# A change to a kernel

A Trainium2 kernel in Tile. Each change is traced through the code before it is run; then its result is given, and at the end why.

## The inputs

From the reference program:

~~~python
D_MODEL = 1024
BATCH = 1
SEQ = 1024
DEPTH = 2
CHUNK = 64
Q_BLOCK = 128
N_MIXERS = 2
HEAD_DIM = 128
N_MEM = 256
MEM_HEADS = 4
MEM_WIDTH = MEM_HEADS * HEAD_DIM
MIX_WIDTH = 2 * D_MODEL
CONV_WIDTH = MIX_WIDTH - MEM_WIDTH
CONV_KERNEL = 31
ATT_HEADS = (MIX_WIDTH - MEM_WIDTH) // HEAD_DIM
ATT_WIDTH = ATT_HEADS * HEAD_DIM
IDX_HEADS = 8
IDX_DIM = 64
TOPK_MAX = 256
ALPHA = (2 * DEPTH) ** 0.25
BETA = (8 * DEPTH) ** -0.25
LN_EPS = 1e-5
NEG = -1e30
A_SIZES = (2 * CONV_WIDTH, MEM_WIDTH, MIX_WIDTH)
B_SIZES = (ATT_WIDTH, HEAD_DIM, HEAD_DIM, IDX_HEADS * IDX_DIM, IDX_DIM, IDX_HEADS, MEM_WIDTH, MIX_WIDTH)
A_IN = sum(A_SIZES)
B_IN = sum(B_SIZES)
kernel_name = "hybrid_conformer_conv_dsa_memory_deepnorm"
_drawn_inputs = setup_inputs
def setup_inputs(seed: int = 0) -> dict:
    key = jax.random.key(seed)
    ks = jax.random.split(key, 24)
    n_a = (DEPTH + 1) // 2
    n_b = DEPTH // 2
    nrm = lambda k, shape, s: jax.random.normal(k, shape, jnp.float32) * s
    return {
        "x": nrm(ks[0], (BATCH, SEQ, D_MODEL), 1.0),
        "mem": nrm(ks[1], (BATCH, N_MEM, D_MODEL), 1.0),
        "mem_ln_g": 1.0 + nrm(ks[2], (D_MODEL,), 0.05),
        "mem_ln_b": nrm(ks[3], (D_MODEL,), 0.01),
        "a_w_in": nrm(ks[4], (n_a, D_MODEL, A_IN), D_MODEL ** -0.5),
        "a_conv_w": nrm(ks[5], (n_a, CONV_KERNEL, CONV_WIDTH), CONV_KERNEL ** -0.5),
        "a_conv_b": nrm(ks[6], (n_a, CONV_WIDTH), 0.01),
        "a_ln_g": 1.0 + nrm(ks[7], (n_a, CONV_WIDTH), 0.05),
        "a_ln_b": nrm(ks[8], (n_a, CONV_WIDTH), 0.01),
        "a_w_mkv": nrm(ks[9], (n_a, D_MODEL, 2 * MEM_WIDTH), D_MODEL ** -0.5),
        "a_w_out": nrm(ks[10], (n_a, MIX_WIDTH, D_MODEL), BETA * MIX_WIDTH ** -0.5),
        "a_post_g": 1.0 + nrm(ks[11], (n_a, D_MODEL), 0.05),
        "a_post_b": nrm(ks[12], (n_a, D_MODEL), 0.01),
        "b_w_in": nrm(ks[13], (n_b, D_MODEL, B_IN), D_MODEL ** -0.5),
        "b_w_mkv": nrm(ks[14], (n_b, D_MODEL, 2 * MEM_WIDTH), D_MODEL ** -0.5),
        "b_w_out": nrm(ks[15], (n_b, MIX_WIDTH, D_MODEL), BETA * MIX_WIDTH ** -0.5),
        "b_post_g": 1.0 + nrm(ks[16], (n_b, D_MODEL), 0.05),
        "b_post_b": nrm(ks[17], (n_b, D_MODEL), 0.01),
    }
def setup_inputs(seed=0):
    import zlib
    import numpy as np
    out = dict(_drawn_inputs(seed))
    spreads = {}
    factors = {'mem': 3.37,
     'mem_ln_g': 8.0,
     'mem_ln_b': 8.0,
     'a_conv_b': 8.0,
     'a_ln_g': 5.429,
     'a_ln_b': 23.798,
     'a_w_mkv': 3.966,
     'a_post_b': 4.281,
     'b_w_mkv': 5.126,
     'b_post_b': 5.761}
    for name, (base, spread) in spreads.items():
        noise = np.random.default_rng([zlib.crc32(name.encode()), seed]).standard_normal(out[name].shape)
        drawn = base * np.exp(spread * noise) if base else spread * noise
        out[name] = __import__('jax').numpy.asarray(drawn.astype(out[name].dtype))
    for name, factor in factors.items():
        out[name] = (out[name] * factor).astype(out[name].dtype)
    return out
~~~

## The kernel

This version passes the check below.

~~~python
import math
from contextlib import ExitStack
import concourse.bass as bass
import concourse.tile as tile
from concourse import mybir
from concourse.masks import make_identity
from concourse._compat import with_exitstack
F32 = mybir.dt.float32
F32R = mybir.dt.float32r
I32 = mybir.dt.int32
BF16 = mybir.dt.bfloat16
AF = mybir.ActivationFunctionType
OP = mybir.AluOpType
AX = mybir.AxisListType
PSUM = bass.MemoryType.PSUM
P = 128
T = 1024
D = 1024
KD = D // P
NMEM = 256
CONV_CH = 1536
NCONV = CONV_CH // P
TAPS = 31
MEM_HEADS = 4
ATT_HEADS = 12
IDX_HEADS = 8
IDX_DIM = 64
TOPK = 256
NB = T // P
ALPHA = 4 ** 0.25
LN_EPS = 1e-5
SCALE = P ** -0.5
BIG = 3.0e33
NEG = -1e30
A_QM = 3072
A_GATE = 3584
B_K = 1536
B_V = 1664
B_QI = 1792
B_KI = 2304
B_QM = 2376
B_GATE = 2888
SLOPES = [2.0 ** -(i + 1) for i in range(8)] + [2.0 ** -((2 * i + 1) / 2) for i in range(4)]
@with_exitstack
def trunk(ctx, tc, x, mem, mem_g, mem_b, a_w_in, conv_w, conv_b, ln_g, ln_b,
          a_w_mkv, a_w_out, a_pg, a_pb, b_w_in, b_w_mkv, b_w_out, b_pg, b_pb, out, dbg=None):
    nc = tc.nc
    dbg = dbg or {}
    def pool(name, side="left", **kw):
        return tc.tile_pool(name=name, bufs=1, side=side, reuse_waits="tile", **kw)
    const = ctx.enter_context(tc.tile_pool(name="const", bufs=1))
    xt = ctx.enter_context(tc.tile_pool(name="xt", bufs=1))
    wp = ctx.enter_context(tc.tile_pool(name="wp", bufs=1))
    small = ctx.enter_context(tc.tile_pool(name="small", bufs=4))
    ps = ctx.enter_context(tc.tile_pool(name="ps", bufs=1, space=PSUM))
    def low(n):
        return tc.high_priority(offset=-n)
    ident = const.tile([P, P], F32, name="ident")
    make_identity(nc, ident)
    ones = const.tile([P, P], F32, name="ones")
    nc.gpsimd.memset(ones, 1.0)
    eps = const.tile([P, 1], F32, name="eps")
    nc.gpsimd.memset(eps, LN_EPS)
    NR = TAPS + 5
    chan = const.tile([P, NCONV, NR], F32, name="chan")
    xhi = xt.tile([P, KD, T], F32R, name="xhi")
    xlo = xt.tile([P, KD, T], F32R, name="xlo")
    cnt = [0]
    def uid():
        cnt[0] += 1
        return cnt[0]
    def psum():
        return ps.tile([P, 512], F32, tag="pj", bufs=2, name=f"pj{uid()}")
    def psum_t():
        return ps.tile([P, 512], F32, tag="pt", bufs=2, name=f"pt{uid()}")
    def split_w(src3, shape):
        n = uid()
        raw = wp.tile(shape, F32, tag="wraw", bufs=4, name=f"wr{n}")
        nc.sync.dma_start(raw, src3)
        hi = wp.tile(shape, F32R, tag="whi", bufs=6, name=f"wh{n}")
        lo = wp.tile(shape, F32R, tag="wlo", bufs=6, name=f"wl{n}")
        nc.scalar.activation(hi, raw, AF.Copy)
        nc.gpsimd.tensor_tensor(lo, raw, hi.bitcast(F32), op=OP.subtract)
        return hi, lo
    def load_cols(w, c0, n=P):
        res = []
        for g in range(2):
            res.append(split_w(w[g * 512:(g + 1) * 512, c0:c0 + n].rearrange("(k p) c -> p k c", p=P), [P, 4, n]))
        return res
    def project(pieces, mhi, mlo, c0, n, o):
        for k in range(KD):
            hi, lo = pieces[k // 4]
            wh, wl = hi[:, k % 4, :], lo[:, k % 4, :]
            xh, xl = mhi[:, k, c0:c0 + n], mlo[:, k, c0:c0 + n]
            nc.tensor.matmul(o, wh, xh, start=(k == 0), stop=False)
            nc.tensor.matmul(o, wh, xl, start=False, stop=False)
            nc.tensor.matmul(o, wl, xh, start=False, stop=(k == KD - 1))
    def split_ps(hi, lo, src):
        nc.scalar.activation(hi, src, AF.Copy)
        nc.vector.tensor_tensor(lo, src, hi.bitcast(F32), op=OP.subtract)
    def split_sb(hi, lo, src):
        nc.scalar.activation(hi, src, AF.Copy)
        nc.gpsimd.tensor_tensor(lo, src, hi.bitcast(F32), op=OP.subtract)
    def ln_stats(src):
        n = uid()
        st = small.tile([P, 2, 6], F32, tag="bnst", name=f"bnst{n}")
        for i in range(2):
            nc.vector.bn_stats(st[:, i, :], src[:, i * 512:(i + 1) * 512])
        mv = small.tile([P, 2], F32, tag="bnmv", name=f"bnmv{n}")
        nc.vector.bn_aggr(mv, st)
        rs = small.tile([P, 1], F32, tag="bnrs", name=f"bnrs{n}")
        nc.scalar.activation(rs, mv[:, 1:2], AF.Sqrt, bias=eps)
        nc.vector.reciprocal(rs, rs)
        nb = small.tile([P, 1], F32, tag="bnnb", name=f"bnnb{n}")
        nc.vector.tensor_scalar(nb, mv[:, 0:1], rs, -1.0, op0=OP.mult, op1=OP.mult)
        return rs, nb
    def layer_norm(dst, src, g, b):
        rs, nb = ln_stats(src)
        nc.scalar.activation(dst, src, AF.Identity, bias=nb, scale=rs)
        nc.gpsimd.tensor_tensor(dst, dst, g, op=OP.mult)
        nc.vector.tensor_tensor(dst, dst, b, op=OP.add)
    def transpose_in(src, hi, lo, t, f=None):
        for g in range(2):
            o = psum_t()
            for j in range(4):
                k = 4 * g + j
                nc.tensor.transpose(o[:, j * P:(j + 1) * P], src[:, k * P:(k + 1) * P], ident)
            dh, dl = hi[:, 4 * g:4 * g + 4, t * P:(t + 1) * P], lo[:, 4 * g:4 * g + 4, t * P:(t + 1) * P]
            split_ps(dh, dl, o.rearrange("p (a b) -> p a b", a=4))
    def dram(name):
        return tc.dram_tile([P, T], F32, name=name)
    SC = {}
    with ExitStack() as actx:
        convp = actx.enter_context(pool("convp"))
        c_sh = convp.tile([P, T], F32, name="c_sh")
        sumd = convp.tile([P, T], F32, name="sumd")
        sumsq = convp.tile([P, T], F32, name="sumsq")
        def co_tile(name):
            return convp.tile([P, T], F32, tag="co", bufs=4, name=name)
        hctx = ExitStack()
        hp = hctx.enter_context(pool("hp"))
        psb = hctx.enter_context(pool("psb", space=PSUM))
        mctx = ExitStack()
        am = mctx.enter_context(pool("am", side="right"))
        for t in range(NB):
            xn = hp.tile([P, T], F32, tag="h", bufs=4, name=f"xn{t}")
            nc.sync.dma_start(xn, x[t * P:(t + 1) * P, :])
            transpose_in(xn, xhi, xlo, t)
        rows = [am.tile([NR, n], F32, tag="sg", bufs=2, name=f"rows{i}") for i, n in enumerate((T, 512))]
        with tc.high_priority(offset=300):
            nc.gpsimd.memset(rows[1][32:, :], 0.0)
            for i, sl in enumerate((slice(0, T), slice(T, CONV_CH))):
                nc.scalar.dma_start(rows[i][:TAPS, :], conv_w[:, sl])
                for j, v in enumerate((conv_b, ln_g, ln_b)):
                    nc.scalar.dma_start(rows[i][TAPS + j:TAPS + j + 1, :], v[sl].unsqueeze(0))
            for j, v in enumerate((mem_g, mem_b)):
                nc.scalar.dma_start(rows[0][TAPS + 3 + j:TAPS + 4 + j, :], v.unsqueeze(0))
        co = psum()
        cv = co[:, :NCONV * NR].rearrange("p (a b) -> p a b", a=NCONV)
        for i in range(NCONV):
            nc.tensor.transpose(cv[:, i, :], rows[i // 8][:, (i % 8) * P:(i % 8 + 1) * P], ident[:NR, :NR])
        nc.vector.tensor_copy(chan, cv)
        mhi = am.tile([P, KD, NMEM], F32R, name="mhi")
        mlo = am.tile([P, KD, NMEM], F32R, name="mlo")
        def mem_prep():
            mn = []
            for t in range(2):
                mt = am.tile([P, T], F32, tag="sg", bufs=2, name=f"mt{t}")
                nc.sync.dma_start(mt, mem[t * P:(t + 1) * P, :])
                rs, nb = ln_stats(mt)
                nc.scalar.activation(mt, mt, AF.Identity, bias=nb, scale=rs)
                mn.append(mt)
            for g in range(4):
                o = psum()
                ov = o.rearrange("p (a b) -> p a b", a=2)
                mf = am.tile([P, 2, NMEM], F32, tag="mp", bufs=1, name=f"mf{g}")
                for j in range(2):
                    k = 2 * g + j
                    for t in range(2):
                        nc.tensor.transpose(ov[:, j, t * P:(t + 1) * P], mn[t][:, k * P:(k + 1) * P], ident)
                    nc.vector.tensor_scalar(mf[:, j, :], ov[:, j, :], chan[:, k, TAPS + 3:TAPS + 4],
                                            chan[:, k, TAPS + 4:TAPS + 5], op0=OP.mult, op1=OP.add)
                split_sb(mhi[:, 2 * g:2 * g + 2, :], mlo[:, 2 * g:2 * g + 2, :], mf)
        def mem_kv(w, h, kv=None, raw=None):
            pc = load_cols(w, h * P)
            o = psum()
            project(pc, mhi, mlo, 0, NMEM, o[:, :NMEM])
            if raw is None:
                split_ps(kv[:, 0:256], kv[:, 512:768], o[:, :NMEM])
            else:
                nc.scalar.activation(raw[:, 0:256], o[:, :NMEM], AF.Copy)
            pc = load_cols(w, 512 + h * P)
            o = psum()
            project(pc, mhi, mlo, 0, NMEM, o[:, :NMEM])
            vt = am.tile([P, NMEM], F32, tag="vt", bufs=1, name=f"vt{uid()}")
            nc.scalar.activation(vt, o[:, :NMEM], AF.Copy)
            o = psum()
            for j in range(2):
                nc.tensor.transpose(o[:, j * P:(j + 1) * P], vt[:, j * P:(j + 1) * P], ident)
            if raw is None:
                split_ps(kv[:, 256:512], kv[:, 768:1024], o[:, :NMEM])
            else:
                nc.scalar.activation(raw[:, 256:512], o[:, :NMEM], AF.Copy)
        def silu_gate(pl, w, c0, dst):
            pc = load_cols(w, c0)
            for hf in range(2):
                o = psum()
                project(pc, xhi, xlo, hf * 512, 512, o)
                nc.scalar.activation(dst[:, hf * 512:(hf + 1) * 512], o, AF.Silu)
        def mem_attn(pl, w_in, qcol, gcol, h, kv, y):
            n = uid()
            sg = pl.tile([P, T], F32, tag="sg", bufs=2, name=f"msg{n}")
            silu_gate(pl, w_in, gcol + CONV_CH + h * P, sg)
            pc = load_cols(w_in, qcol + h * P)
            qh = pl.tile([P, T], F32R, tag="mqh", bufs=1, name=f"mqh{n}")
            ql = pl.tile([P, T], F32R, tag="mql", bufs=1, name=f"mql{n}")
            for hf in range(2):
                o = psum()
                project(pc, xhi, xlo, hf * 512, 512, o)
                split_ps(qh[:, hf * 512:(hf + 1) * 512], ql[:, hf * 512:(hf + 1) * 512], o)
            kh, vh, kl, vl = (kv[:, i * 256:(i + 1) * 256] for i in range(4))
            for hf in range(2):
                pn = pl.tile([P, 4, NMEM], F32, tag="mp", bufs=1, name=f"mp{n}_{hf}")
                mx = small.tile([P, 4], F32, tag="mx", name=f"mx{n}_{hf}")
                sm = small.tile([P, 4], F32, tag="sm", name=f"sm{n}_{hf}")
                for jj in range(2):
                    o = psum_t()
                    ov = o.rearrange("p (a b) -> p a b", a=2)
                    for j in range(2):
                        b = hf * 4 + jj * 2 + j
                        qs = slice(b * P, (b + 1) * P)
                        nc.tensor.matmul(ov[:, j, :], qh[:, qs], kh, start=True, stop=False)
                        nc.tensor.matmul(ov[:, j, :], qh[:, qs], kl, start=False, stop=False)
                        nc.tensor.matmul(ov[:, j, :], ql[:, qs], kh, start=False, stop=True)
                    ms = mx[:, jj * 2:jj * 2 + 2]
                    nc.vector.tensor_reduce(ms, ov, axis=AX.X, op=OP.max)
                    nc.vector.tensor_scalar(ms, ms, -SCALE, None, op0=OP.mult)
                    for j in range(2):
                        i = jj * 2 + j
                        nc.scalar.activation(pn[:, i, :], ov[:, j, :], AF.Exp, bias=mx[:, i:i + 1], scale=SCALE,
                                             accum_out=sm[:, i:i + 1])
                nc.vector.reciprocal(sm, sm)
                for i in range(4):
                    nc.gpsimd.tensor_scalar(pn[:, i, :], pn[:, i, :], sm[:, i:i + 1], 1.0, op0=OP.mult, op1=OP.mult)
                ph = pl.tile([P, 2, 512], F32R, tag="mph", bufs=1, name=f"mph{n}_{hf}")
                plo = pl.tile([P, 2, 512], F32R, tag="mpl", bufs=1, name=f"mpl{n}_{hf}")
                for k in range(2):
                    o = psum_t()
                    for i in range(4):
                        nc.tensor.transpose(o[:, i * P:(i + 1) * P], pn[:, i, k * P:(k + 1) * P], ident)
                    split_ps(ph[:, k, :], plo[:, k, :], o)
                o = psum_t()
                for k in range(2):
                    vs = slice(k * P, (k + 1) * P)
                    nc.tensor.matmul(o, vh[:, vs], ph[:, k, :], start=(k == 0), stop=False)
                    nc.tensor.matmul(o, vh[:, vs], plo[:, k, :], start=False, stop=False)
                    nc.tensor.matmul(o, vl[:, vs], ph[:, k, :], start=False, stop=(k == 1))
                hs = slice(hf * 512, (hf + 1) * 512)
                nc.vector.tensor_tensor(y[:, hs], o, sg[:, hs], op=OP.mult)
        def u_pair(i):
            h = hp.tile([P, T], F32, tag="h", bufs=4, name=f"h{i}")
            pg = load_cols(a_w_in, CONV_CH + i * P)
            pa = load_cols(a_w_in, i * P)
            for hf in range(2):
                og = psum()
                project(pg, xhi, xlo, hf * 512, 512, og)
                sig = hp.tile([P, 512], F32, tag="sig", bufs=2, name=f"sig{i}_{hf}")
                nc.scalar.activation(sig, og, AF.Sigmoid)
                oa = psum()
                project(pa, xhi, xlo, hf * 512, 512, oa)
                nc.vector.tensor_tensor(h[:, hf * 512:(hf + 1) * 512], oa, sig, op=OP.mult)
            return h
        conv_out = [None] * NCONV
        d_dram = [None] * NCONV
        def conv_pair(hs, i0):
            accs = []
            for i, h in zip((i0, i0 + 1), hs):
                acc = psb.tile([P, T], F32, tag="acc", bufs=2, name=f"acc{i}")
                nc.scalar.activation(acc, h, AF.Identity, bias=chan[:, i, TAPS:TAPS + 1], scale=chan[:, i, TAPS - 1:TAPS])
                accs.append(acc)
            for s in range(TAPS - 1, 0, -1):
                for i, h, acc in zip((i0, i0 + 1), hs, accs):
                    w = chan[:, i, TAPS - 1 - s:TAPS - s]
                    if s > 1:
                        dst = acc
                    else:
                        conv_out[i] = dst = co_tile(f"co{i}")
                        nc.scalar.activation(dst[:, 0:1], acc[:, 0:1], AF.Copy)
                    nc.vector.scalar_tensor_tensor(dst[:, s:], h[:, :T - s], w, acc[:, s:], op0=OP.mult, op1=OP.add)
            for i in (i0, i0 + 1):
                conv_stat(i)
        def conv_stat(i):
            d = conv_out[i]
            if i == 0:
                for hf in range(2):
                    o = psum()
                    nc.tensor.matmul(o, ones, d[:, hf * 512:(hf + 1) * 512], start=True, stop=True)
                    nc.scalar.activation(c_sh[:, hf * 512:(hf + 1) * 512], o, AF.Copy, scale=1.0 / P)
            nc.gpsimd.tensor_tensor(d, d, c_sh, op=OP.subtract)
            if i == 0:
                nc.scalar.activation(sumd, d, AF.Copy)
                nc.scalar.activation(sumsq, d, AF.Square)
            else:
                sq = hp.tile([P, T], F32, tag="sq", bufs=1, name=f"sq{i}")
                nc.scalar.activation(sq, d, AF.Square)
                nc.gpsimd.tensor_tensor(sumd, sumd, d, op=OP.add)
                nc.gpsimd.tensor_tensor(sumsq, sumsq, sq, op=OP.add)
            if i < NCONV - 4:
                d_dram[i] = dram(f"d_dram{i}")
                nc.sync.dma_start(d_dram[i], d)
        ymem_dram = [dram(f"yma{h}") for h in range(MEM_HEADS)]
        gate_dram = [dram(f"ga{i}") for i in range(NCONV)]
        kvb_dram = [dram(f"kvb{h}") for h in range(MEM_HEADS)]
        def head_a(h):
            kv = am.tile([P, T], F32R, tag="kv", bufs=1, name=f"kva{h}")
            mem_kv(a_w_mkv, h, kv=kv)
            y = am.tile([P, T], F32, tag="y", bufs=1, name=f"ya{h}")
            mem_attn(am, a_w_in, A_QM, A_GATE, h, kv, y)
            nc.sync.dma_start(ymem_dram[h], y)
        def kv_b(h):
            kr = am.tile([P, 512], F32, tag="mp", bufs=1, name=f"kvr{h}")
            mem_kv(b_w_mkv, h, raw=kr)
            nc.sync.dma_start(kvb_dram[h][:, :512], kr)
        def gate_a(i):
            sg = am.tile([P, T], F32, tag="sg", bufs=2, name=f"ga{i}")
            silu_gate(am, a_w_in, A_GATE + i * P, sg)
            nc.sync.dma_start(gate_dram[i], sg)
        def u_conv(i):
            hs = [u_pair(i), u_pair(i + 1)]
            with low(50000):
                conv_pair(hs, i)
        u_conv(0)
        u_conv(2)
        mem_prep()
        gate_a(0)
        u_conv(4)
        head_a(0)
        u_conv(6)
        head_a(1)
        u_conv(8)
        head_a(2)
        u_conv(10)
        head_a(3)
        for i in range(1, NCONV):
            gate_a(i)
        for h in range(MEM_HEADS):
            kv_b(h)
        mctx.close()
        if "A1" in dbg:
            for i in range(NCONV):
                if d_dram[i] is not None:
                    continue
                nc.sync.dma_start(out[i * 64:i * 64 + 64, :], conv_out[i][:64])
            return
        octx = ExitStack()
        ao = octx.enter_context(pool("ao", side="right"))
        acc = [ao.tile([P, T], F32, name=f"accA{t}") for t in range(NB)]
        def out_group(w_out, k0, yh, yl, acc, t_order, first=None, after=None):
            wts, cur = None, None
            for (hf, t) in t_order:
                if hf != cur:
                    cur = hf
                    wts = [split_w(w_out[(k0 + k) * P:(k0 + k + 1) * P, hf * 512:(hf + 1) * 512], [P, 512])
                           for k in range(4)]
                o = psum()
                tsl = slice(t * P, (t + 1) * P)
                for k in range(4):
                    wh, wl = wts[k]
                    nc.tensor.matmul(o, yh[:, k, tsl], wh, start=(k == 0), stop=False)
                    nc.tensor.matmul(o, yh[:, k, tsl], wl, start=False, stop=False)
                    nc.tensor.matmul(o, yl[:, k, tsl], wh, start=False, stop=(k == 3))
                a = acc[t][:, hf * 512:(hf + 1) * 512]
                if first is not None:
                    xr = first(t, hf)
                    nc.vector.scalar_tensor_tensor(a, xr, ALPHA, o, op0=OP.mult, op1=OP.add)
                else:
                    nc.vector.tensor_tensor(a, o, a, op=OP.add)
                if after is not None:
                    after(t, hf)
        half_major = [(hf, t) for hf in range(2) for t in range(NB)]
        last_order = [(hf, q * 4 + t) for q in range(2) for hf in range(2) for t in range(4)]
        def load_y(pl, src, dh, dl):
            raw = pl.tile([P, T], F32, tag="gt", bufs=2, name=f"yraw{uid()}")
            nc.sync.dma_start(raw, src)
            split_sb(dh, dl, raw)
        for h in range(MEM_HEADS):
            load_y(ao, ymem_dram[h], xhi[:, h, :], xlo[:, h, :])
        def xres(t, hf):
            xr = ao.tile([P, 512], F32, tag="xr", bufs=2, name=f"xr{t}_{hf}")
            nc.sync.dma_start(xr, x[t * P:(t + 1) * P, hf * 512:(hf + 1) * 512])
            return xr
        stp = psum_t()
        for t in range(NB):
            nc.tensor.matmul(stp[:, t:t + 1], sumd[:, t * P:(t + 1) * P], ones[:, 0:1], start=True, stop=True)
            nc.tensor.matmul(stp[:, 8 + t:9 + t], sumsq[:, t * P:(t + 1) * P], ones[:, 0:1], start=True, stop=True)
        stv = small.tile([P, 16], F32, name="stv")
        nc.vector.tensor_scalar(stv, stp[:, :16], 1.0 / CONV_CH, None, op0=OP.mult)
        m2 = small.tile([P, 8], F32, name="m2")
        nc.vector.tensor_tensor(m2, stv[:, 0:8], stv[:, 0:8], op=OP.mult)
        nc.vector.tensor_tensor(stv[:, 8:16], stv[:, 8:16], m2, op=OP.subtract)
        nc.scalar.activation(stv[:, 8:16], stv[:, 8:16], AF.Sqrt, bias=eps)
        nc.vector.reciprocal(stv[:, 8:16], stv[:, 8:16])
        bc = [sumd, sumsq]
        for q in range(2):
            for g in range(2):
                dgt = ao.tile([P, 4, P], F32, tag="xr", bufs=2, name=f"dg{q}_{g}")
                o = psum_t()
                for j in range(4):
                    t = q * 8 + g * 4 + j
                    nc.vector.tensor_scalar(dgt[:, j, :], ident, stv[:, t:t + 1], None, op0=OP.mult)
                nc.tensor.matmul(o, ones, dgt.rearrange("p a b -> p (a b)"), start=True, stop=True)
                nc.scalar.activation(bc[q][:, g * 512:(g + 1) * 512], o, AF.Copy)
        mean_b, rstd_b = bc
        out_group(a_w_out, 12, xhi[:, 0:4, :], xlo[:, 0:4, :], acc, half_major, first=xres)
        def conv_y(i, dh, dl):
            if d_dram[i] is not None:
                d = co_tile(f"dr{i}")
                nc.sync.dma_start(d, d_dram[i])
            else:
                d = conv_out[i]
            gt = ao.tile([P, T], F32, tag="gt", bufs=2, name=f"gt{i}")
            nc.sync.dma_start(gt, gate_dram[i])
            nc.vector.tensor_tensor(d, d, mean_b, op=OP.subtract)
            nc.vector.tensor_tensor(d, d, rstd_b, op=OP.mult)
            nc.scalar.activation(d, d, AF.Silu, bias=chan[:, i, TAPS + 2:TAPS + 3], scale=chan[:, i, TAPS + 1:TAPS + 2])
            nc.vector.tensor_tensor(d, d, gt, op=OP.mult)
            split_sb(dh, dl, d)
        hctx.close()
        yy = octx.enter_context(pool("yy"))
        yhi = yy.tile([P, 4, T], F32R, name="yhi")
        ylo = yy.tile([P, 4, T], F32R, name="ylo")
        groups = [([8, 9, 10, 11], xhi[:, 4:8, :], xlo[:, 4:8, :]), ([0, 1, 2, 3], xhi[:, 0:4, :], xlo[:, 0:4, :]),
                  ([4, 5, 6, 7], yhi, ylo)]
        for ids, yh, yl in groups[:2]:
            for j, i in enumerate(ids):
                conv_y(i, yh[:, j, :], yl[:, j, :])
            out_group(a_w_out, ids[0], yh, yl, acc, half_major)
        ids, yh, yl = groups[2]
        for j, i in enumerate(ids):
            conv_y(i, yh[:, j, :], yl[:, j, :])
        pgt, pbt = co_tile("pgt"), co_tile("pbt")
        nc.sync.dma_start(pgt, a_pg.partition_broadcast(P))
        nc.sync.dma_start(pbt, a_pb.partition_broadcast(P))
        x1_dram = [dram(f"x1_{t}") for t in range(NB)]
        done = [0] * NB
        def finish_a(t, hf):
            done[t] += 1
            if done[t] < 2:
                return
            z = co_tile(f"x1n{t}")
            layer_norm(z, acc[t], pgt, pbt)
            nc.sync.dma_start(x1_dram[t], z)
            transpose_in(z, xhi, xlo, t)
            if "A2" in dbg:
                nc.sync.dma_start(out[t * P:(t + 1) * P, :], z)
        out_group(a_w_out, ids[0], yh, yl, acc, last_order, after=finish_a)
        octx.close()
    if "A2" in dbg:
        return
    with ExitStack() as bctx:
        bs = bctx.enter_context(pool("bs"))
        slots = [bs.tile([P, T], F32, name=f"xs{i}") for i in range(5)]
        where = {2: (0, 0), 4: (0, 384), 3: (1, 0), 0: (1, 512), 1: (1, 640), 5: (2, 0), 6: (3, 0), 7: (4, 0)}
        def nk(b):
            return (b + 1) * P
        def parts(b):
            n = nk(b)
            return [(0, n)] if n <= 512 else [(0, n // 2), (n // 2, n // 2)]
        def xs(b):
            i, c = where[b]
            return slots[i][:, c:c + nk(b)]
        def in_parts(ap, b):
            return ap.rearrange("p (a c) -> p a c", a=len(parts(b)))
        kh = bs.tile([P, T], F32R, name="kh")
        kl = bs.tile([P, T], F32R, name="kl")
        vh = bs.tile([P, NB, P], F32R, name="vh")
        vl = bs.tile([P, NB, P], F32R, name="vl")
        tau = bs.tile([P, 6], F32, name="tau")
        gate_d = [dram(f"gb{i}") for i in range(ATT_HEADS)]
        yb_d = [dram(f"yb{i}") for i in range(ATT_HEADS + MEM_HEADS)]
        psS_ctx = ExitStack()
        psS = psS_ctx.enter_context(pool("psS", space=PSUM))
        def psum_s():
            return psS.tile([P, 2, 512], F32, tag="S", bufs=2, name=f"S{uid()}")
        with ExitStack() as ictx:
            bi = ictx.enter_context(pool("bi"))
            NQ = T - 2 * P
            kf = bi.tile([P, T], F32, name="kf")
            wt = bi.tile([P, T], F32, name="wt")
            khh = bi.tile([P, T], F32R, name="khh")
            kll = bi.tile([P, T], F32R, name="kll")
            win = bi.tile([P, 6, IDX_HEADS], F32, name="win")
            pc = load_cols(b_w_in, B_KI, IDX_DIM + IDX_HEADS)
            for hf in range(2):
                hs = slice(hf * 512, (hf + 1) * 512)
                o = psum()
                project(pc, xhi, xlo, hf * 512, 512, o[:IDX_DIM + IDX_HEADS, :])
                nc.scalar.activation(kf[:IDX_DIM, hs], o[:IDX_DIM, :], AF.Copy)
                nc.scalar.activation(wt[64:72, hs], o[64:72, :], AF.Copy)
                nc.sync.dma_start(kf[64:128, hs], kf[0:64, hs])
                nc.scalar.activation(khh[:, hs], kf[:, hs], AF.Copy)
                nc.vector.tensor_tensor(kll[:, hs], kf[:, hs], khh[:, hs].bitcast(F32), op=OP.subtract)
            qs = []
            for i in range(4):
                pc = load_cols(b_w_in, B_QI + i * P)
                qf = bi.tile([P, NQ], F32, tag="qf", bufs=2, name=f"qf{i}")
                for c, n in ((0, 512), (512, 256)):
                    o = psum()
                    project(pc, xhi, xlo, 2 * P + c, n, o[:, :n])
                    nc.scalar.activation(qf[:, c:c + n], o[:, :n], AF.Copy)
                qw = bi.tile([P, NQ], F32, tag="qw", bufs=1, name=f"qw{i}")
                nc.sync.dma_start(qw[0:64, :], qf[64:128, :])
                nc.sync.dma_start(qw[64:128, :], qf[0:64, :])
                hw = bi.tile([P, NQ], F32R, tag="hw", bufs=1, name=f"hw{i}")
                nc.scalar.activation(hw, qw, AF.Copy)
                for e in range(2):
                    t = bi.tile([P, NQ], F32R, name=f"qs{2 * i + e}")
                    a, z = slice(64 * e, 64 * e + 64), slice(64 - 64 * e, 128 - 64 * e)
                    nc.scalar.activation(t[a, :], qf[a, :], AF.Copy)
                    nc.vector.tensor_tensor(t[z, :], qw[z, :], hw[z, :].bitcast(F32), op=OP.subtract)
                    qs.append((t, a))
            o = psum()
            ov = o[:, :6 * IDX_HEADS].rearrange("p (a b) -> p a b", a=6)
            for b in range(2, NB):
                nc.tensor.transpose(ov[:, b - 2, :], wt[64:72, b * P:(b + 1) * P], ident[64:72, 64:72])
            nc.vector.tensor_copy(win, ov)
            for b in range(2, NB):
                n = nk(b)
                blk = slice((b - 2) * P, (b - 1) * P)
                pt = parts(b)
                for h in range(IDX_HEADS):
                    t, a = qs[h]
                    S = psum_s()
                    for i, (c, m) in enumerate(pt):
                        nc.tensor.matmul(S[:, i, :m], t[:, blk], khh[:, c:c + m], start=True, stop=False)
                        nc.tensor.matmul(S[:, i, :m], t[a, blk], kll[a, c:c + m], start=False, stop=True)
                    r = bi.tile([P, T], F32, tag="relu", bufs=2, name=f"relu{b}_{h}")
                    nc.scalar.activation(in_parts(r[:, :n], b), S[:, :len(pt), :pt[0][1]], AF.Relu)
                    w = win[:, b - 2, h:h + 1]
                    if h == 0:
                        nc.vector.tensor_scalar(xs(b), r[:, :n], w, None, op0=OP.mult)
                    else:
                        nc.vector.scalar_tensor_tensor(xs(b), r[:, :n], w, xs(b), op0=OP.mult, op1=OP.add)
                nc.gpsimd.memset(xs(b)[0:64, n - 64:n], NEG)
            pc = load_cols(b_w_in, B_K)
            for hf in range(2):
                hs = slice(hf * 512, (hf + 1) * 512)
                o = psum()
                project(pc, xhi, xlo, hf * 512, 512, o)
                split_ps(kh[:, hs], kl[:, hs], o)
            pc = load_cols(b_w_in, B_V)
            vt = bi.tile([P, T], F32, name="vt")
            for hf in range(2):
                o = psum()
                project(pc, xhi, xlo, hf * 512, 512, o)
                nc.scalar.activation(vt[:, hf * 512:(hf + 1) * 512], o, AF.Copy)
            for hf in range(2):
                o = psum()
                for j in range(4):
                    k = hf * 4 + j
                    nc.tensor.transpose(o[:, j * P:(j + 1) * P], vt[:, k * P:(k + 1) * P], ident)
                split_ps(vh[:, hf * 4:hf * 4 + 4, :], vl[:, hf * 4:hf * 4 + 4, :], o.rearrange("p (a b) -> p a b", a=4))
        if "B1" in dbg:
            for b in range(2, NB):
                nc.sync.dma_start(out[b * P:(b + 1) * P, :nk(b)], xs(b))
            return
        with ExitStack() as kctx:
            bm = kctx.enter_context(pool("bm"))
            def threshold():
                def stile(name, dt=F32, bufs=1):
                    return bm.tile([P, 6], dt, tag="s" + name, bufs=bufs, name=name + str(uid()))
                def count(th, c):
                    for b in range(2, NB):
                        j = bm.tile([P, T], BF16, tag="junk", bufs=1, name=f"junk{uid()}")
                        nc.vector.tensor_scalar(j[:, :nk(b)], xs(b), th[:, b - 2:b - 1], None, op0=OP.is_ge, op1=OP.add,
                                                accum_out=c[:, b - 2:b - 1])
                m = stile("m", I32)
                nc.vector.memset(m, 0)
                sgn = stile("sgn")
                c = stile("c")
                nc.vector.memset(sgn, 0.0)
                count(sgn, c)
                nc.vector.tensor_scalar(sgn, c, TOPK - 0.5, 2.0, op0=OP.is_ge, op1=OP.mult)
                nc.vector.tensor_scalar(sgn, sgn, -1.0, None, op0=OP.add)
                for bit in range(30, -1, -1):
                    cand = stile("cand", I32)
                    nc.vector.tensor_scalar(cand, m, 1 << bit, None, op0=OP.bitwise_or)
                    cf = stile("cf")
                    nc.vector.tensor_tensor(cf, cand.bitcast(F32), sgn, op=OP.mult)
                    c = stile("c")
                    count(cf, c)
                    nc.vector.scalar_tensor_tensor(c, c, -(TOPK - 0.5), sgn, op0=OP.add, op1=OP.mult)
                    kp = stile("kp", I32)
                    nc.vector.tensor_scalar(kp, c, 0.0, None, op0=OP.is_gt)
                    nc.vector.copy_predicated(m, kp, cand)
                mf = m.bitcast(F32)
                up = stile("up")
                nc.vector.scalar_tensor_tensor(up, mf, 0.6 * 2.0 ** -23, mf, op0=OP.mult, op1=OP.add)
                nc.vector.tensor_scalar(up, up, 2.0 ** -126, -1.0, op0=OP.max, op1=OP.mult)
                pos = stile("pos", I32)
                nc.vector.tensor_scalar(pos, sgn, 0.0, None, op0=OP.is_gt)
                nc.vector.tensor_copy(tau, up)
                nc.vector.copy_predicated(tau, pos, mf)
            def select():
                it = bm.tile([P, T], I32, tag="dist", bufs=1, name="iota")
                nc.gpsimd.iota(it, pattern=[[1, T]], base=0, channel_multiplier=-1)
                D0 = bm.tile([P, T], F32, name="D0")
                nc.vector.tensor_copy(D0, it)
                off = bm.tile([P, NB], F32, name="off")
                for b in range(NB):
                    nc.gpsimd.memset(off[:, b:b + 1], -float(P * b))
                for b in range(2):
                    nc.scalar.activation(xs(b), D0[:, :nk(b)], AF.Abs, bias=off[:, b:b + 1])
                for b in range(2, NB):
                    n = nk(b)
                    x = xs(b)
                    th = tau[:, b - 2:b - 1]
                    cg = bm.tile([P, 1], F32, tag="cg", bufs=2, name=f"cg{b}")
                    eq = bm.tile([P, T], F32, tag="eq", bufs=1, name=f"eq{b}")[:, :n]
                    cs = bm.tile([P, T], F32, tag="cs", bufs=1, name=f"cs{b}")[:, :n]
                    dist = bm.tile([P, T], F32, tag="dist", bufs=1, name=f"dist{b}")[:, :n]
                    nc.vector.tensor_scalar(cs, x, th, None, op0=OP.is_gt, op1=OP.add, accum_out=cg)
                    nc.vector.tensor_scalar(cg, cg, -1.0, float(TOPK), op0=OP.mult, op1=OP.add)
                    nc.vector.tensor_scalar(eq, x, th, None, op0=OP.is_equal)
                    nc.vector.tensor_tensor_scan(cs, eq, eq, 0.0, op0=OP.add, op1=OP.max)
                    nc.vector.scalar_tensor_tensor(eq, cs, cg, eq, op0=OP.is_gt, op1=OP.mult)
                    nc.vector.scalar_tensor_tensor(eq, x, th, eq, op0=OP.is_lt, op1=OP.max)
                    nc.scalar.activation(dist, D0[:, :n], AF.Abs, bias=off[:, b:b + 1])
                    nc.vector.scalar_tensor_tensor(x, eq, BIG, dist, op0=OP.mult, op1=OP.add)
                for b in range(NB):
                    nc.gpsimd.memset(xs(b)[0:64, nk(b) - 64:nk(b)], BIG)
            with low(2500):
                threshold()
                select()
            for h in range(MEM_HEADS):
                kr = bm.tile([P, 512], F32, tag="kvr", bufs=1, name=f"kvrb{h}")
                nc.sync.dma_start(kr, kvb_dram[h][:, :512])
                kv = bm.tile([P, T], F32R, tag="kv", bufs=1, name=f"kvB{h}")
                split_sb(kv[:, :512], kv[:, 512:], kr)
                y = bm.tile([P, T], F32, tag="y", bufs=2, name=f"ymb{h}")
                mem_attn(bm, b_w_in, B_QM, B_GATE, h, kv, y)
                nc.sync.dma_start(yb_d[ATT_HEADS + h], y)
            for i in range(ATT_HEADS):
                sg = bm.tile([P, T], F32, tag="sg", bufs=2, name=f"gB{i}")
                silu_gate(bm, b_w_in, B_GATE + i * P, sg)
                nc.sync.dma_start(gate_d[i], sg)
        if "B2" in dbg:
            for b in range(NB):
                nc.sync.dma_start(out[b * P:(b + 1) * P, :nk(b)], xs(b))
            return
        with ExitStack() as tctx:
            ba = tctx.enter_context(pool("ba"))
            for h in range(ATT_HEADS):
                pc = load_cols(b_w_in, h * P)
                qh = ba.tile([P, T], F32R, tag="qh", bufs=2, name=f"qh{h}")
                ql = ba.tile([P, T], F32R, tag="ql", bufs=2, name=f"ql{h}")
                for hf in range(2):
                    o = psum()
                    project(pc, xhi, xlo, hf * 512, 512, o)
                    split_ps(qh[:, hf * 512:(hf + 1) * 512], ql[:, hf * 512:(hf + 1) * 512], o)
                sg = ba.tile([P, T], F32, tag="sg", bufs=1, name=f"sgB{h}")
                nc.sync.dma_start(sg, gate_d[h])
                y = ba.tile([P, T], F32, tag="y", bufs=1, name=f"yB{h}")
                pv = None
                for j in range(4):
                    ptiles = []
                    mx = small.tile([P, 2], F32, tag="mx", name=f"mxB{h}_{j}")
                    sm = small.tile([P, 2], F32, tag="sm", name=f"smB{h}_{j}")
                    for e in range(2):
                        b = 2 * j + e
                        n = nk(b)
                        blk = slice(b * P, (b + 1) * P)
                        pt = parts(b)
                        S = psum_s()
                        for i, (c, m) in enumerate(pt):
                            m = max(m, 256)
                            nc.tensor.matmul(S[:, i, :m], qh[:, blk], kh[:, c:c + m], start=True, stop=False)
                            nc.tensor.matmul(S[:, i, :m], qh[:, blk], kl[:, c:c + m], start=False, stop=False)
                            nc.tensor.matmul(S[:, i, :m], ql[:, blk], kh[:, c:c + m], start=False, stop=True)
                        t = ba.tile([P, T], F32, tag="t", bufs=3, name=f"t{h}_{b}")[:, :n]
                        nc.vector.scalar_tensor_tensor(in_parts(t, b), in_parts(xs(b), b), -SLOPES[h] / SCALE,
                                                       S[:, :len(pt), :pt[0][1]], op0=OP.mult, op1=OP.add)
                        nc.vector.tensor_reduce(mx[:, e:e + 1], t, axis=AX.X, op=OP.max)
                        nc.vector.tensor_scalar(mx[:, e:e + 1], mx[:, e:e + 1], -SCALE, None, op0=OP.mult)
                        nc.scalar.activation(t, t, AF.Exp, bias=mx[:, e:e + 1], scale=SCALE, accum_out=sm[:, e:e + 1])
                        nc.vector.reciprocal(sm[:, e:e + 1], sm[:, e:e + 1])
                        nc.gpsimd.tensor_scalar(t, t, sm[:, e:e + 1], 1.0, op0=OP.mult, op1=OP.mult)
                        ptiles.append(t)
                    ph = ba.tile([P, NB, 256], F32R, tag="ph", bufs=2, name=f"ph{h}_{j}")
                    pl = ba.tile([P, NB, 256], F32R, tag="pl", bufs=2, name=f"pl{h}_{j}")
                    for kp in range(j + 1):
                        o = psum()
                        ov = o.rearrange("p (a b) -> p a b", a=2)
                        for kk in range(2):
                            k = 2 * kp + kk
                            for e in range(2):
                                if k <= 2 * j + e:
                                    nc.tensor.transpose(ov[:, kk, e * P:(e + 1) * P], ptiles[e][:, k * P:(k + 1) * P], ident)
                        if kp < j:
                            split_ps(ph[:, 2 * kp:2 * kp + 2, :], pl[:, 2 * kp:2 * kp + 2, :], ov)
                        else:
                            split_ps(ph[:, 2 * j, :], pl[:, 2 * j, :], ov[:, 0, :])
                            split_ps(ph[:, 2 * j + 1, P:], pl[:, 2 * j + 1, P:], ov[:, 1, P:])
                            nc.gpsimd.memset(ph[:, 2 * j + 1, :P].bitcast(F32), 0.0)
                            nc.gpsimd.memset(pl[:, 2 * j + 1, :P].bitcast(F32), 0.0)
                    if j % 2 == 0:
                        pv = psum()
                    po = pv[:, (j % 2) * 256:(j % 2) * 256 + 256]
                    last = 2 * j + 1
                    for k in range(last + 1):
                        nc.tensor.matmul(po, vh[:, k, :], ph[:, k, :], start=(k == 0), stop=False)
                        nc.tensor.matmul(po, vh[:, k, :], pl[:, k, :], start=False, stop=False)
                        nc.tensor.matmul(po, vl[:, k, :], ph[:, k, :], start=False, stop=(k == last))
                    if j % 2 == 1:
                        hs = slice((j // 2) * 512, (j // 2 + 1) * 512)
                        nc.vector.tensor_tensor(y[:, hs], pv, sg[:, hs], op=OP.mult)
                nc.sync.dma_start(yb_d[h], y)
        psS_ctx.close()
    with ExitStack() as octx:
        bo = octx.enter_context(pool("bo"))
        acc = [bo.tile([P, T], F32, name=f"accB{t}") for t in range(NB)]
        gt, bt = bo.tile([P, T], F32, name="gtB"), bo.tile([P, T], F32, name="btB")
        nc.sync.dma_start(gt, b_pg.partition_broadcast(P))
        nc.sync.dma_start(bt, b_pb.partition_broadcast(P))
        def x1res(t, hf):
            xr = bo.tile([P, 512], F32, tag="xr", bufs=3, name=f"xrB{t}_{hf}")
            nc.sync.dma_start(xr, x1_dram[t][:, hf * 512:(hf + 1) * 512])
            return xr
        doneb = [0] * NB
        def finish_b(t, hf):
            doneb[t] += 1
            if doneb[t] < 2:
                return
            z = bo.tile([P, T], F32, tag="z", bufs=2, name=f"zB{t}")
            layer_norm(z, acc[t], gt, bt)
            nc.sync.dma_start(out[t * P:(t + 1) * P, :], z)
        for gi, k0 in enumerate((12, 0, 4, 8)):
            sl = slice(4 * (gi % 2), 4 * (gi % 2) + 4)
            yh, yl = xhi[:, sl, :], xlo[:, sl, :]
            for j in range(4):
                load_y(bo, yb_d[k0 + j], yh[:, j, :], yl[:, j, :])
            out_group(b_w_out, k0, yh, yl, acc, last_order if gi == 3 else half_major,
                      first=x1res if gi == 0 else None, after=finish_b if gi == 3 else None)
_INS = ["x", "mem", "mem_ln_g", "mem_ln_b", "a_w_in", "a_conv_w", "a_conv_b", "a_ln_g", "a_ln_b", "a_w_mkv", "a_w_out",
        "a_post_g", "a_post_b", "b_w_in", "b_w_mkv", "b_w_out", "b_post_g", "b_post_b"]
_SQUEEZE = {n for n in _INS if n not in ("mem_ln_g", "mem_ln_b")}
def kernel(**inputs):
    import numpy as _np
    import concourse.bacc as _bacc
    import concourse.tile as _tile
    from concourse import mybir as _mybir
    from concourse.bass_utils import run_bass_kernel_spmd as _run
    nc = _bacc.Bacc("TRN2", target_bir_lowering=False, num_devices=1)
    arrays, args = {}, []
    for name in _INS:
        a = _np.ascontiguousarray(inputs[name])
        arrays[f"in_{name}_dram"] = a
        ap = nc.dram_tensor(f"in_{name}_dram", a.shape, _mybir.dt.from_np(a.dtype), kind="ExternalInput").ap()
        args.append(ap[0] if name in _SQUEEZE else ap)
    shape = inputs["x"].shape
    o = nc.dram_tensor("out_0_dram", shape, F32, kind="ExternalOutput").ap()
    with _tile.TileContext(nc) as tc:
        trunk(tc, *args, o[0])
    r = _run(nc, [arrays], core_ids=[0])
    return r.results[0]["out_0_dram"]
~~~

## The check

Each version is built for the chip and then run in the instruction-level simulator with its race detector on. The run must end, and the outputs must be finite and agree with the reference within bounds. A version can fail by a data race, a semaphore race, a deadlock, NaN or inf, wrong values, a read of memory that it has not written, or a refusal by the build. The simulator fills memory that was never written with NaN and refuses most reads of bytes that still belong to an earlier tile. Tile gives a tile its slot at its first write; tiles of one tag take their slots in the order in which the code first writes them, while other ready work may be reordered; a deadlock over slots is found when the kernel is built.

## Change 1, to the kernel above

~~~diff
--- before.py
+++ after.py
@@ -53,6 +53,7 @@
     wp = ctx.enter_context(tc.tile_pool(name="wp", bufs=1))
     small = ctx.enter_context(tc.tile_pool(name="small", bufs=4))
     ps = ctx.enter_context(tc.tile_pool(name="ps", bufs=1, space=PSUM))
+    KVB_AT = (4, 6, 8, 11)
     def low(n):
         return tc.high_priority(offset=-n)
     ident = const.tile([P, P], F32, name="ident")
@@ -75,7 +76,7 @@
         return ps.tile([P, 512], F32, tag="pt", bufs=2, name=f"pt{uid()}")
     def split_w(src3, shape):
         n = uid()
-        raw = wp.tile(shape, F32, tag="wraw", bufs=4, name=f"wr{n}")
+        raw = wp.tile(shape, F32, tag="wraw", bufs=3, name=f"wr{n}")
         nc.sync.dma_start(raw, src3)
         hi = wp.tile(shape, F32R, tag="whi", bufs=6, name=f"wh{n}")
         lo = wp.tile(shape, F32R, tag="wlo", bufs=6, name=f"wl{n}")
@@ -132,13 +133,13 @@
     SC = {}
     with ExitStack() as actx:
         convp = actx.enter_context(pool("convp"))
-        c_sh = convp.tile([P, T], F32, name="c_sh")
         sumd = convp.tile([P, T], F32, name="sumd")
         sumsq = convp.tile([P, T], F32, name="sumsq")
         def co_tile(name):
             return convp.tile([P, T], F32, tag="co", bufs=4, name=name)
         hctx = ExitStack()
         hp = hctx.enter_context(pool("hp"))
+        c_sh = hp.tile([P, T], F32, name="c_sh")
         psb = hctx.enter_context(pool("psb", space=PSUM))
         mctx = ExitStack()
         am = mctx.enter_context(pool("am", side="right"))
@@ -192,7 +193,7 @@
             pc = load_cols(w, 512 + h * P)
             o = psum()
             project(pc, mhi, mlo, 0, NMEM, o[:, :NMEM])
-            vt = am.tile([P, NMEM], F32, tag="vt", bufs=1, name=f"vt{uid()}")
+            vt = am.tile([P, NMEM], F32, tag="y", bufs=1, name=f"vt{uid()}")
             nc.scalar.activation(vt, o[:, :NMEM], AF.Copy)
             o = psum()
             for j in range(2):
@@ -292,10 +293,11 @@
         def conv_stat(i):
             d = conv_out[i]
             if i == 0:
+                o = psb.tile([P, T], F32, tag="acc", bufs=2, name="cmean")
                 for hf in range(2):
-                    o = psum()
-                    nc.tensor.matmul(o, ones, d[:, hf * 512:(hf + 1) * 512], start=True, stop=True)
-                    nc.scalar.activation(c_sh[:, hf * 512:(hf + 1) * 512], o, AF.Copy, scale=1.0 / P)
+                    hs = slice(hf * 512, (hf + 1) * 512)
+                    nc.tensor.matmul(o[:, hs], ones, d[:, hs], start=True, stop=True)
+                    nc.scalar.activation(c_sh[:, hs], o[:, hs], AF.Copy, scale=1.0 / P)
             nc.gpsimd.tensor_tensor(d, d, c_sh, op=OP.subtract)
             if i == 0:
                 nc.scalar.activation(sumd, d, AF.Copy)
@@ -343,8 +345,12 @@
         head_a(3)
         for i in range(1, NCONV):
             gate_a(i)
-        for h in range(MEM_HEADS):
-            kv_b(h)
+            if i in KVB_AT:
+                kv_b(KVB_AT.index(i))
+        hctx.close()
+        yy = actx.enter_context(pool("yy"))
+        yhi = yy.tile([P, 4, T], F32R, name="yhi")
+        ylo = yy.tile([P, 4, T], F32R, name="ylo")
         mctx.close()
         if "A1" in dbg:
             for i in range(NCONV):
@@ -384,7 +390,7 @@
             nc.sync.dma_start(raw, src)
             split_sb(dh, dl, raw)
         for h in range(MEM_HEADS):
-            load_y(ao, ymem_dram[h], xhi[:, h, :], xlo[:, h, :])
+            load_y(ao, ymem_dram[h], yhi[:, h, :], ylo[:, h, :])
         def xres(t, hf):
             xr = ao.tile([P, 512], F32, tag="xr", bufs=2, name=f"xr{t}_{hf}")
             nc.sync.dma_start(xr, x[t * P:(t + 1) * P, hf * 512:(hf + 1) * 512])
@@ -411,7 +417,7 @@
                 nc.tensor.matmul(o, ones, dgt.rearrange("p a b -> p (a b)"), start=True, stop=True)
                 nc.scalar.activation(bc[q][:, g * 512:(g + 1) * 512], o, AF.Copy)
         mean_b, rstd_b = bc
-        out_group(a_w_out, 12, xhi[:, 0:4, :], xlo[:, 0:4, :], acc, half_major, first=xres)
+        out_group(a_w_out, 12, yhi, ylo, acc, half_major, first=xres)
         def conv_y(i, dh, dl):
             if d_dram[i] is not None:
                 d = co_tile(f"dr{i}")
@@ -425,10 +431,6 @@
             nc.scalar.activation(d, d, AF.Silu, bias=chan[:, i, TAPS + 2:TAPS + 3], scale=chan[:, i, TAPS + 1:TAPS + 2])
             nc.vector.tensor_tensor(d, d, gt, op=OP.mult)
             split_sb(dh, dl, d)
-        hctx.close()
-        yy = octx.enter_context(pool("yy"))
-        yhi = yy.tile([P, 4, T], F32R, name="yhi")
-        ylo = yy.tile([P, 4, T], F32R, name="ylo")
         groups = [([8, 9, 10, 11], xhi[:, 4:8, :], xlo[:, 4:8, :]), ([0, 1, 2, 3], xhi[:, 0:4, :], xlo[:, 0:4, :]),
                   ([4, 5, 6, 7], yhi, ylo)]
         for ids, yh, yl in groups[:2]:
~~~

### Trace

1. The hunks in order.
 - `KVB_AT = (4, 6, 8, 11)` is a new Python tuple.
 - `wraw` goes from 4 slots to 3, 2048 bytes each.
 - `c_sh` (4096 bytes) moves from `convp` to `hp`.
 - `vt` in `mem_kv` moves from tag `vt` to tag `y` of `am`, bufs=1.
 - The mean in `conv_stat(0)` uses a `[P, T]` PSUM tile `cmean` of tag `acc` instead of two `psum()` tiles.
 - The `kv_b` calls are interleaved with the later `gate_a` calls. `hctx.close()` and the opening of `yy` move before `mctx.close()`, and `yy` now belongs to `actx`.
 - `load_y` for the memory heads and the first `out_group` use `yhi`/`ylo` instead of `xhi`/`xlo[:, 0:4]`.
 - The old close and `yy` block is removed.

2. `KVB_AT` and coverage. The loop `for i in range(1, NCONV)` runs 1..11. At i=4, 6, 8 and 11, `KVB_AT.index(i)` gives 0, 1, 2 and 3. Every `kvb_dram[h][:, :512]` is therefore written once, before phase B reads it by `kvb_dram[h][:, :512]`. `kv_b` reads `mhi`/`mlo`, written by `mem_prep()` earlier, and `am` is still open at i=11. Complete.

3. `wraw` with 3 slots. Can a group of four weights lock? `out_group` calls `split_w` four times. Raw 0, 1 and 2 take the slots, and raw 3 needs raw 0 to be released. Raw 0 is read only by `activation(hi, raw, AF.Copy)` and the subtract into `lo`, neither of which needs raw 3. Four of the six `whi`/`wlo` slots are taken by this group. In the next half, `hi` 4 and 5 take the free two, and 6 waits for matmuls of the preceding half, whose four weights are all already converted by code order. In `u_pair`, four pairs are live, also under six. The chain points backwards only, so fewer slots mean less prefetch.

4. `vt` on tag `y`. In `head_a(h)` the order of first writes is `vt` (K/V preparation), then `ya{h}`, written at the end of `mem_attn` by `nc.vector.tensor_tensor(y[:, hs], o, sg[:, hs], op=OP.mult)`. `vt`'s last readers are the two transposes inside `mem_kv`, which feed only `kv`. So `ya0` waits on transposes that do not need `ya0`. `vt` of head 1 waits for the store `nc.sync.dma_start(ymem_dram[h], y)` of head 0, which depends on nothing later. After head 3 come four `vt` tiles alone. The slot is sized to the larger shape, 4096 bytes, and `vt` occupies 1024 of it; all 256 columns are written before the transposes. No cycle and no unwritten byte.

5. `cmean`. Tag `acc` has 2 slots of 4096 bytes, two banks each. In `conv_pair` 0 the first writes are `acc0`, `acc1`, then `cmean` in `conv_stat(0)`, then `acc2`, `acc3`.
 Does `cmean` wait on something that waits on it? It needs a slot from `acc0` or `acc1`. Their last readers are the s=1 vector operations, and the column-0 Copy into `co0` and `co1`. Those do not involve `cmean`; in code they precede it, since `conv_stat` runs after the whole tap loop. `acc2` and `acc3` come later and wait on `acc1` and on `cmean`'s two Copies. No cycle.
 Operands: `o[:, 0:512]` and `o[:, 512:1024]` are each exactly one 2 KiB bank, so each matmul stays within a bank, as the Trainium skill's PSUM page demands. Both are `start=True, stop=True`, so each is a complete group. While ScalarE reads half 0, TensorE may write half 1: different banks. PSUM total: `pj` 2 + `pt` 2 + `acc` 4 = 8 banks, unchanged.

6. `c_sh` in `hp`. It is written in `conv_stat(0)` in two halves covering 0..1023, and read by every `conv_stat(i)` subtract through i=11. All come from `u_conv`, the last call being `u_conv(10)`, traced before `hctx.close()`. No later line names `c_sh`, and it has its own allocation, apart from tag `h`.

7. Pool order. Left: `convp`, `hp`, then after the close `yy` on top of `convp`. Right: `am`, then `ao`. `hp` is the top of the left stack when closed; `am` stands on the other side. `psb` closes with it, and every `acc` and `cmean` use is already traced. At the end, `octx.close()` frees `ao`, then leaving `actx` closes `yy` before `convp`. Properly nested.

8. Space, because `yy` (32768) is open with `am`. In bytes per partition, small tiles rounded to 32:
 - const: 512+512+32+1728 = 2784.
 - xt: 65536. wp: 15×2048 = 30720.
 - small: 4×(64+32+32+32+32+32+64+32) = 1280.
 - convp: 8192+16384 = 24576.
 - am: `sg` 8192, `mhi` 8192, `mlo` 8192, and seven of 4096 (`mp`, `mqh`, `mql`, `mph`, `mpl`, `kv`, `y`) = 53248.
 - hp: `h` 16384, `sig` 4096, `sq` 4096, `c_sh` 4096 = 28672.
 Common sum 178144. With `hp`: 206816. With `yy`: 210912. The Trainium skill's SBUF page gives 224−16, about 208 KiB; about 1,900 bytes remain. With `ao` (32768+4096+8192 = 45056) the sum is 202720. Phase B loses 2048 bytes. It fits, narrowly.

9. `yhi`/`ylo` over the old `hp` bytes. Could a write of `yhi` precede a late, low-priority convolution read of `h`? The pool is made with `reuse_waits="tile"`, so the first write waits for the overlapped `hp` tiles' releases. Could that deadlock? The convolutions need `h`, `acc`, `co` and `c_sh`. Co 0..7 are freed by their stores; co 8..11 fill the four slots, and their statistics need no `ao` or `yy` tile. So the convolutions end independently of `load_y`. The two `gt` slots used by `load_y` merely wait for it.

10. Readers of `yhi`. `load_y` writes rows h=0..3, all 1024 columns, hi and lo. `out_group(a_w_out, 12, yhi, ylo, ...)` reads `yh[:, k, tsl]`, k=0..3. Is the reuse by group 2 ordered? `conv_y(4..7)` writes the same named tile after those matmuls in code, a tracked write-after-read. Group 0 uses `xhi[:, 4:8]` and group 1 `xhi[:, 0:4]`, each fully written by `conv_y` before its `out_group`; earlier projection reads of `xhi` are ordered against them. `finish_a` rewrites `xhi` while group 2 reads only `yhi`, after group 1's tracked reads.

11. Weighing. Arithmetic is unchanged; only locations and order move. The riskiest new access is the first write of `yhi` over `hp` bytes, closed by `reuse_waits="tile"` and convolutions that depend on nothing later. The tightest count is 210912 bytes of about 208 KiB. The forecast is that the version passes.

Verdict before the run: it passes the check (chance of passing: 86 in 100).

### Result

The version passed the check.

## Why change 1 passed

A near version deadlocked:

~~~text
DeadlockException: Deadlock detected!
Tile vt254_4115 (needed by I-4116, InstActivation from kernel.py::197) is waiting for a slot of tag 'mp' of pool 'am' (bufs=1); all of that tag's slots are held by kvr0_4039.
Tile wh267_4295 (needed by I-4297, InstActivation from kernel.py::83) is waiting for a slot of tag 'whi' of pool 'wp' (bufs=6); all of that tag's slots are held by wh256_4125, wh257_4131, wh260_4191, wh261_4197, wh264_4257, wh265_4263.
Tile wr273_4344 (needed by I-4345, InstDMACopy from kernel.py::80) is waiting for a slot of tag 'wraw' of pool 'wp' (bufs=3); all of that tag's slots are held by wr267_4293, wr268_4299, wr272_4338.
[cut]
~~~

From that version to this one:

~~~diff
--- before.py
+++ after.py
@@ -194,5 +194,5 @@
             o = psum()
             project(pc, mhi, mlo, 0, NMEM, o[:, :NMEM])
-            vt = am.tile([P, NMEM], F32, tag="mp", bufs=1, name=f"vt{uid()}")
+            vt = am.tile([P, NMEM], F32, tag="y", bufs=1, name=f"vt{uid()}")
             nc.scalar.activation(vt, o[:, :NMEM], AF.Copy)
             o = psum()
~~~

The easiest break is the new home of `vt` in `mem_kv`: a tag with one slot, taken while other tiles of the same call are live. The rule, from the check's text and the message, is that a tile takes its slot at its first write and waits while the slot is held.

In `kv_b`, `kr` takes tag `mp`, and `mem_kv` first writes it in `nc.scalar.activation(raw[:, 0:256], o[:, :NMEM], AF.Copy)`, before `vt`. Its second half is written only after `vt` has been transposed, and its store follows. In the near version `vt` also had `tag="mp"`, so it needed the release of `kvr0`, which needed `vt`. The message names this pair: `vt254_4115` waits for `mp`, held by `kvr0_4039`. The `whi` and `wraw` waits are likely the queue behind it.

With `tag="y", bufs=1` the loop is gone. In `head_a`, `mem_kv` finishes with `vt` before `mem_attn` first writes `y`; the next `vt` waits only for `nc.sync.dma_start(ymem_dram[h], y)`. In `kv_b` no `y` tile is written besides `vt`. The kernel before the change gave `vt` its own tag `vt`.

The trace in hindsight. The forecast was right. Step 4 decided it: it runs the first writes on tag `y` through the heads and the four later `vt` tiles and finds only backward waits. It did not compare `vt` with `kr` on `mp`, the pair that broke the near version, but its order on `y` is sufficient. The recount agrees: 178144 common bytes, 206816 with `hp`, 210912 with `yy`, about 1,900 below the limit of about 208 KiB. The pass settles for this build and simulator that the space fits and that the slot chains of steps 3, 5 and 9 end. Step 9 took the meaning of `reuse_waits="tile"` from its name; the pass is consistent with that reading. On a chip: not run.

To carry over. When a temporary tile moves to a shared tag with one slot, check in every caller which tile of that tag is already written and whether its remaining writes or reads depend on the temporary.
